# A change to a kernel

A Trainium2 kernel in raw Bass. Each change is traced through the code before it is run; then its result is given, and at the end why.

## The inputs

From the reference program:

~~~python
D_MODEL = 1024
BATCH = 1
SEQ = 128
DEPTH = 2
DEC_BATCH = 1
DEC_SEQ = 512
PAST_LEN = 128
GRID_W = 64
HEAD_DIM = 64
N_Q_HEADS = 8
N_KV_HEADS = 2
Q_PER_KV = N_Q_HEADS // N_KV_HEADS
ATTN_W = N_Q_HEADS * HEAD_DIM
KV_W = N_KV_HEADS * HEAD_DIM
WINDOW = 128
BLOCK = 128
ATTN_SCALE = 0.125
ROPE_THETA = 10000.0
NEG = -1e30
RWKV_HEADS = 4
RWKV_W = RWKV_HEADS * HEAD_DIM
DECAY_RANK = 64
ICLR_RANK = 64
GATE_RANK = 128
SHIFT_WIDTH = 3
DECAY_SCALE = 0.6065306597126334
GN_EPS = 64e-5
RWKV_IN_W = 3 * RWKV_W + GATE_RANK + 2 * DECAY_RANK + 2 * ICLR_RANK
RWKV_SPLITS = (RWKV_W, 2 * RWKV_W, 3 * RWKV_W, 3 * RWKV_W + GATE_RANK,
               3 * RWKV_W + GATE_RANK + 2 * DECAY_RANK)
FNET_GROUPS = 4
FNET_W = FNET_GROUPS * HEAD_DIM
MIX_W = ATTN_W + RWKV_W + FNET_W
IN_W = ATTN_W + 2 * KV_W + RWKV_IN_W + FNET_W
IN_SPLITS = (ATTN_W, ATTN_W + KV_W, ATTN_W + 2 * KV_W, ATTN_W + 2 * KV_W + RWKV_IN_W)
D_FF = -(-8 * D_MODEL // (3 * 256)) * 256
RMS_EPS = 1e-6
~~~

The reference program's inputs, by name, type and shape:

~~~text
x_prompt: float32 [1, 128, 1024]
x_sample: float32 [1, 512, 1024]
cache_k: float32 [1, 2, 128, 2, 64]
cache_v: float32 [1, 2, 128, 2, 64]
state_rwkv: float32 [1, 2, 2, 4, 64, 64]
c: float32 [1, 1024]
c_ctx: float32 [1024]
w_ada: float32 [2, 1024, 6144]
b_ada: float32 [2, 6144]
norm_mix_g: float32 [2, 1024]
norm_ffn_g: float32 [2, 1024]
w_in: float32 [2, 1024, 2176]
w_out: float32 [2, 1024, 1024]
attn_sink: float32 [2, 8]
rwkv_shift_w: float32 [2, 3, 1152]
rwkv_w0: float32 [2, 2, 256]
rwkv_w_up: float32 [2, 2, 64, 256]
rwkv_a0: float32 [2, 2, 256]
rwkv_a_up: float32 [2, 2, 64, 256]
rwkv_g_up: float32 [2, 128, 256]
rwkv_k_k: float32 [2, 256]
rwkv_k_a: float32 [2, 256]
rwkv_r_k: float32 [2, 4, 64]
rwkv_ln_g: float32 [2, 256]
rwkv_ln_b: float32 [2, 256]
ffn_w_in: float32 [2, 1024, 5632]
ffn_w_out: float32 [2, 2816, 1024]
norm_final_g: float32 [1024]
~~~

## The kernel

This version passes the check below. Parts that the changes do not touch are left out, as marked.

~~~python
import math
import numpy as np
import concourse.bass as bass
from concourse import mybir
from contextlib import ExitStack
D = 1024
NC_ = 128
NL = 512
T = NL + NC_
DEPTH = 2
KT = D // 128
DFF = 2816
# ... lines 13 to 27 left out
PARTS = ((0, 6), (6, 12), (12, 17), (17, 22))
HT = max(b - a for a, b in PARTS)
NPLAIN = 2
NFAST = FT - NPLAIN
FAST = [max(a, NPLAIN) - NPLAIN for a, b in PARTS]
QW = T // 4
# ... lines 34 to 36 left out
def chunk_order():
    proj = [("rw", i) for i in range(5)] + [("q", 0), ("q", 1), ("k", 0), ("v", 0), ("fn", 0), ("fn", 1)]
    order = [(0, "ada", i) for i in range(4)]
    for l in range(DEPTH):
        ahead = [(l + 1, "ada", i) for i in range(8)] if l + 1 < DEPTH else []
        order.append((l,) + proj[0])
        if l == 0:
            order += [(0, "ada", i) for i in range(4, 8)]
        ada = 8
        for now, then in zip(proj, proj[1:]):
            order.append((l,) + then)
            if now[0] == "rw" and now[1] < 4:
                order += [(l, "ada", ada), (l, "ada", ada + 1)]
                ada += 2
        order += [(l, "ada", i) for i in range(ada, 24)]
        wo = [(l, "wo", i) for i in range(4)]
        order += wo[:2] + ahead[:2] + wo[2:3] + ahead[2:4] + wo[3:] + ahead[4:6]
# ... lines 54 to 60 stand in the diff
CHUNK_AT = {c: i for i, c in enumerate(CHUNKS)}
NCHUNK = len(CHUNKS)
DMAS = {"ada": 1, "rw": 1, "q": 4, "k": 1, "v": 1, "fn": 1, "wo": 3, "f1": 2, "f2": 1}
def ready_counts():
# ... lines 65 to 72 left out
def split_units():
# ... lines 74 to 77 left out
    for i in range(NPLAIN):
        u += [(("gate", i), ("f1", i), 0, KT), (("up", i), ("f1", i), 1, KT)]
# ... lines 80 to 82 left out
UNITS = split_units()
NUNIT = len(UNITS)
UNIT_OF = {x[0]: n for n, x in enumerate(UNITS)}
NPROJ = UNIT_OF[("out", 0)]
FFN0 = UNIT_OF[("gate", 0)]
PAIR_ENDS = (1, 3, 5)
# ... lines 89 to 94 stand in the diff
    o += [("rw", m) for m in range(9)]
    def lora(kind, t):
        return [(kind, t, 0), (kind, t, 1)]
# ... lines 98 to 103 left out
    for i in range(NPLAIN):
        o += [("gate", i), ("up", i)]
# ... lines 106 to 110 left out
ITEMS = item_order()
ITEM_AT = {x: i for i, x in enumerate(ITEMS)}
POST = [(kind, t) for kind in ("mean", "var", "vinv", "g") for t in range(2)]
POST_AT = {x: i for i, x in enumerate(POST)}
NITEM = len(ITEMS)
assert NITEM % 2 == 0 and len(ITEM_AT) == NITEM
# ... lines 117 to 174 left out
def fast_pairs(part):
    a, b = PARTS[part]
    return range(FAST[part], b - NPLAIN)
# ... lines 178 to 180 left out
    def __init__(self, sem, per_layer, primed=0):
        self.sem, self.per, self.made, self.primed = sem, per_layer, 0, primed
# ... lines 183 to 185 left out
    def upto(self, l, n):
        assert l * self.per + n + self.primed > 0
        return l * self.per + n + self.primed
# ... lines 189 to 194 left out
        self.eng, self.sem, self.n = eng, sem, 0
# ... lines 196 to 201 left out
def build(nc, I, O):
# ... lines 203 to 209 left out
    with ctx:
# ... lines 211 to 235 left out
        mats = sb("mats", [128, 9, 128])
# ... lines 237 to 272 left out
        with ExitStack() as part:
            def sbp(name, shape):
                return part.enter_context(nc.sbuf_tensor(name, shape, f32r))
# ... lines 276 to 284 left out
        T_hi = sbr("T_hi", [128, KT, T])
        hid_hi = sbr("hid_hi", [128, HT, T])
# ... lines 287 to 292 left out
        UNIT_AT = [hid_hi[:, 2:6, :].rearrange("p k t -> p (k t)"), hid_lo[:, 2:6, :].rearrange("p k t -> p (k t)")]
# ... lines 294 to 296 left out
        ident, swapm, onesD, ones64, mean64 = (mats[:, i, :] for i in range(5))
# ... lines 298 to 312 left out
        rot = mixv(15366, T)
# ... lines 314 to 366 left out
        rate_sq = (e01[:, 0, :], rot)
# ... lines 368 to 376 left out
        ps = [PS[:, i, :] for i in range(8)]
# ... lines 378 to 388 left out
        def chunk_at(key):
            return side_at[SIDE.index(key)] if key in SIDE else ring[:, CHUNK_AT[key] % SLOTS, :]
        def landed(e, key):
            if key in SIDE:
                e.wait_ge(side_ready[SIDE.index(key)], 16)
            else:
                e.wait_ge(w_ready[CHUNK_AT[key] % SLOTS], READY[CHUNK_AT[key]])
        wh_ready = sig("wh_ready", NUNIT)
        wl_ready = sig("wl_ready", NUNIT, primed=4)
# ... lines 398 to 400 left out
        acc_ready = sig("acc_ready", NITEM)
# ... lines 402 to 406 left out
        sq_used = sig("sq_used", 2 * (KT - 1))
        sq_pair = sig("sq_pair", 6)
# ... lines 409 to 463 left out
        hid_sig = sig("hid_sig", NPLAIN)
# ... lines 465 to 479 left out
        def acc_item(name):
            i = ITEM_AT[name]
# ... lines 482 to 488 left out
        def taken(e, l, name):
            i = ITEM_AT[name]
# ... lines 491 to 494 left out
        def unit_weights(l, u):
            _, ck, g, nk = UNITS[u]
            raw_w = chunk_at((l,) + ck)[:, 0:2 * nk * 128].rearrange("p (k c) -> p k c", k=nk)
            if u < 2:
                flat = h_lo[:, 4 * u:4 * u + 4, :].rearrange("p k t -> p (k t)")
                parts = [flat[:, nk * 128 * i:nk * 128 * (i + 1)].rearrange("p (k c) -> p k c", k=nk) for i in range(2)]
            elif u == NPROJ:
                parts = [rows_[:, 0:2, :].rearrange("p a t -> p (a t)")[:, 0:nk * 128].rearrange("p (k c) -> p k c", k=nk)
                         for rows_ in (row_lo[:, 13:15, :], in_lo[:, 4:6, :])]
# ... lines 504 to 509 stand in the diff
                    flat = UNIT_AT[u % 2]
                else:
                    flat = F2_AT[(u - FFN0 - 2 * NPLAIN) % KT % 3]
                parts = [flat[:, nk * 128 * i:nk * 128 * (i + 1)].rearrange("p (k c) -> p k c", k=nk) for i in range(2)]
# ... lines 514 to 529 left out
        def fast_ring(l, si):
            n = CHUNK_AT[(l, "f1", si + NPLAIN)]
            return n, ring[:, n % SLOTS, :].rearrange("p (k c) -> p k c", k=KT)
        def fast_in(q):
            first, second, left, right = slice(0, 4), slice(4, 8), slice(0, TH), slice(TH, T)
            own_, k, c = {A11: (0, first, left), A12: (0, second, left), S2_: (1, second, right), S1_: (1, first, left),
                          S3_: (1, first, right), S4_: (0, second, right), A22: (1, second, left)}[q]
            hi, lo = ((h_hi, h_lo), (T_hi, T_lo))[own_]
            return hi[:, k, c], lo[:, k, c], h[:, k, c]
        KK_SUM = [ps[4][:, 128 + QW * t:128 + QW * t + QW] for t in range(2)]
# ... lines 540 to 563 left out
        def _(e):
            e.dma_start(crow[0:8, :], I["c"][0].rearrange("(a p) -> a p", p=128)).then_inc(ld_const, 16)
            e.dma_start(crow[8:16, :], I["c_ctx"].rearrange("(a p) -> a p", p=128)).then_inc(ld_const, 16)
            e.dma_start(mats[:, :, :], I["t_mats"]).then_inc(ld_const, 16)
# ... lines 568 to 579 left out
            def transform_tables(l):
                e.wait_ge(acc_ready.sem, acc_ready.upto(l, ITEM_AT[("fn", 0)] + 1))
# ... lines 582 to 592 left out
            for n, (l, kind, i) in enumerate(CHUNKS):
# ... lines 594 to 602 left out
                if n >= SLOTS:
# ... lines 604 to 606 left out
                    elif old[0] == "f1" and old[1] >= NPLAIN:
                        e.wait_ge(bl_ready.sem, bl_ready.upto(lo, 7 * (old[1] - NPLAIN + 1)))
                    else:
                        e.wait_ge(wl_ready.sem, wl_ready.upto(lo, LAST_UNIT[old] + 1))
# ... lines 611 to 618 left out
                elif kind == "rw":
                    w_ = 256 if i < 4 else 128
                    e.dma_start(dst[:, :, 0:w_], src(I["w_in"], 768 + 256 * i, w_)).then_inc(done, 16)
                elif kind == "q":
# ... lines 623 to 626 left out
                elif kind in ("k", "v", "fn"):
                    c0 = {"k": 512, "v": 640, "fn": 1920 + 128 * i}[kind]
                    e.dma_start(dst[:, :, 0:128], src(I["w_in"], c0, 128)).then_inc(done, 16)
                elif kind == "wo":
# ... lines 631 to 638 left out
                elif kind == "f1":
# ... lines 640 to 656 left out
        def _(e):
# ... lines 658 to 663 left out
            params(e, 0)
            e.wait_ge(mn_zero, 5)
            e.wait_ge(xT_ps, 11)
# ... lines 667 to 676 stand in the diff
                    e.dma_start(attmask[:, :], I["t_attmask"]).then_inc(ld_tab, 16)
                    e.dma_start(reset[:, :], I["t_reset"]).then_inc(ld_tab, 16)
                layer_before(e, l)
# ... lines 680 to 688 left out
                def bonus_weighted(t):
                    e.wait_ge(rk_raw.sem, rk_raw.upto(l, t + 1))
                    nc.gpsimd.tensor_scalar(bon[t], bon[t], par[:, PR_RK + t:PR_RK + t + 1], None,
# ... lines 692 to 698 stand in the diff
                        kind(t)
                e.wait_ge(ld_rope.sem, ld_rope.upto(l, 16))
                for r in range(5):
                    weight_low(UNIT_OF[("q", 2)] + r)
# ... lines 703 to 705 left out
                weight_low(NPROJ - 1)
# ... lines 707 to 740 left out
                def add_squares(la, which, k):
                    e.wait_ge(sq_ready.sem, sq_ready.upto(la, which * KT + k + 1))
                    nc.gpsimd.tensor_tensor(sq[:, 1, :], sq[:, 1, :], sq[:, 0, :], ADD).then_inc(sq_pair(), 1)
                for u in range(NPROJ, FFN0):
                    weight_low(u)
                    k = u - NPROJ - 2
                    if k in PAIR_ENDS:
# ... lines 748 to 754 stand in the diff
                        add_squares(l + 1, 0, k)
        @block.tensor
        def _(e):
# ... lines 758 to 772 left out
            def quarters(out, w, k, n, v):
                for c in range(4):
                    last = mm(out[32 * c:32 * c + 32, 0:QW], w, v[:, QW * c:QW * c + QW], start=(k == 0), stop=(k == n - 1))
                return last
            def spread(lat, cx, v):
                for at, n, c in ((0, QW, 0), (QW, QW, 1), (2 * QW, QW, 2), (3 * QW, NL - 3 * QW, 3), (NL, NC_, 3)):
                    w = mats[:, 5 + c, :]
                    out = cx[:, at - NL:at - NL + n] if at >= NL else lat[:, at:at + n]
                    last = mm(out, w, v[:, at - QW * c:at - QW * c + n], start=True, stop=True)
                return last
            for l in range(DEPTH):
# ... lines 784 to 787 left out
                def chunk(name, of=None):
                    key = (l if of is None else of,) + name
# ... lines 790 to 794 left out
                def norm_part(la, which, k):
# ... lines 796 to 799 left out
                    done = sq_used if k < KT - 1 else nsum_ready
                    quarters(ps[5], onesD[:, 0:32], k, KT, sq[:, k % 2, :]).then_inc(
                        done(), 1)
                def pair_part(which, k):
# ... lines 804 to 806 left out
                    if k in PAIR_ENDS:
                        e.wait_ge(sq_pair.sem, sq_pair.upto(l, (0 if which else 3) + k // 2 + 1))
                        quarters(ps[5], onesD[:, 0:32], k - 1, KT, sq[:, 1, :]).then_inc(sq_used(2), 2)
                    else:
                        norm_part(la, which, k)
                def last_part(k):
                    if k in PAIR_ENDS:
                        e.wait_ge(sq_pair.sem, sq_pair.upto(l, 3 + k // 2 + 1))
                    else:
                        e.wait_ge(sq_ready.sem, sq_ready.upto(DEPTH, k + 1))
                    if k in PAIR_ENDS or k >= KT - 2:
# ... lines 818 to 822 left out
                        last.then_inc((sq_used if k < KT - 1 else nsum_ready).sem, 2 if k in PAIR_ENDS else 1)
# ... lines 824 to 829 left out
                def warm(n, bank=6):
                    for _ in range(n):
                        mm(ps[bank][:, 0:256], ident, mats[:, 0:2, :], start=True, stop=True)
                def inverse(which):
                    lat, cx = begin(("inv", which))
                    e.wait_ge(rms_inv.sem, rms_inv.upto(l, which + 1))
# ... lines 836 to 843 stand in the diff
                    if j >= 2:
                        e.wait_ge(mrow_sb.sem, mrow_sb.upto(la, j - 1))
                    bank = ps[6 + j % 2]
                    w = [chunk(("ada", 2 * j + i), la)[:, 0:2048].rearrange("p (k c) -> p k c", k=KT) for i in range(2)]
                    for k in range(KT):
                        for c in range(4):
                            last = mm(bank[32 * c:32 * c + 32, 0:128], csil[:, k, :],
                                      w[c // 2][:, k, 128 * (c % 2):128 * (c % 2) + 128],
                                      start=(k == 0), stop=(k == KT - 1))
                    last.then_inc(ada_done(2), 2)
# ... lines 854 to 857 left out
                              ident.rearrange("p (g s) -> p g s", g=4)[:, :, 0:2], start=True, stop=True)
                    last.then_inc(mcol_ps(), 1)
                def unit(u, order, total, first=0):
# ... lines 861 to 867 stand in the diff
                    if name[0] == "out":
                        hi, lo = row_hi, row_lo
                    w_hi, w_lo = unit_weights(l, u)[2:]
                    for n, (k, p) in enumerate(order, first):
                        if u in (0, FFN0) and p == 0:
                            e.wait_ge(h_ready.sem, h_ready.upto(l, which * KT + k + 1))
                        if u in (0, FFN0) and p == 2:
# ... lines 875 to 877 left out
                        if u == NPROJ and p == 0:
                            e.wait_ge(row_high.sem, row_high.upto(l, ROW_AT[k] + 1))
                        if u == NPROJ and p == 2:
                            e.wait_ge(row_low.sem, row_low.upto(l, ROW_AT[k] + 1))
                        w = (w_lo if p == 1 else w_hi)[:, k, :]
                        v = (lo[:, ROW_LO[k], :] if lo is row_lo else lo[:, k, :]) if p == 2 else (
                            hi[k] if hi is row_hi else hi[:, k, :])
                        mm(lat[:, 0:TH], w, v[:, 0:TH], start=(n == 0), stop=(n == total - 1))
                        last = mm(cx[:, 0:TH], w, v[:, TH:T], start=(n == 0), stop=(n == total - 1))
                    if first + len(order) == total:
                        last.then_inc(acc_ready(), 1)
# ... lines 889 to 921 left out
                def small():
                    e.wait_ge(ld_prow[l], 16 * 15)
                    lat, cx = begin(("small", 0))
                    tr(lat[:, 0:NPR], prow[:, :], ident[0:NPR, 0:NPR]).then_inc(acc_ready(), 1)
                if l == 0:
# ... lines 927 to 931 left out
                    ada_rows(0, l)
# ... lines 933 to 935 left out
                    ada_rows(1, l)
                    inverse(0)
                    ada_cols(1, l)
                    warm(8)
# ... lines 940 to 946 left out
                if l > 0:
                    warm(4)
                if l > 0:
                    inverse(0)
                warm(4, 3 if l > 0 else 6)
                if l > 0:
                    first_two(0)
                else:
                    for k0 in (0, KT // 2):
# ... lines 956 to 959 left out
                        if k0 == 0:
                            ada_rows(2, l)
                            ada_rows(3, l)
# ... lines 963 to 968 left out
                ada_rows(4, l)
                for m in range(2, 9):
                    whole(UNIT_OF[("rw", m)])
                    if m % 2 == 0:
                        ada_cols(3 + m // 2, l)
                    if m % 2 == 1:
                        ada_rows(4 + m // 2, l)
                def lora_rows(kind, t):
                    which, src = {"w": (0, 7), "a": (1, 8)}[kind]
                    for d in range(2):
                        lat, cx = begin((kind, t, d))
                        both(lat, cx, lora[64 * d:64 * d + 64, which, 128 * t:128 * t + 128], 0, 1,
                             ush[64 * d:64 * d + 64, src, :]).then_inc(acc_ready(), 1)
                whole(UNIT_OF[("q", 0)])
                whole(UNIT_OF[("q", 1)])
# ... lines 984 to 986 left out
                whole(UNIT_OF[("q", 2)])
                swap(1)
                whole(UNIT_OF[("q", 3)])
                swap(2)
                whole(UNIT_OF[("k", 0)])
                swap(3)
                whole(UNIT_OF[("v", 0)])
                swap(4)
                whole(UNIT_OF[("fn", 0)])
# ... lines 996 to 1000 left out
                ada_rows(8, l)
                fn1 = [(k, 2) for k in range(KT)] + [(k, p) for k in range(KT) for p in range(2)]
                unit(UNIT_OF[("fn", 1)], fn1[:KT], 3 * KT).then_inc(lo_read(), 1)
                ada_cols(8, l)
                unit(UNIT_OF[("fn", 1)], fn1[KT:14], 3 * KT, KT)
                e.wait_ge(kk_inv.sem, kk_inv.upto(l, 2))
                for t in range(2):
                    spread(*KINV[t], rate_sq[t][:, 0:QW]).then_inc(kinv_ps(), 1)
                unit(UNIT_OF[("fn", 1)], fn1[14:20], 3 * KT, 14)
# ... lines 1010 to 1013 left out
                unit(UNIT_OF[("fn", 1)], fn1[20:], 3 * KT, 20)
# ... lines 1015 to 1021 left out
                tr(cx[:, 256:384], ckv[:, 0, :], ident).then_inc(acc_ready(), 1)
                e.wait_ge(a0_taken.sem, a0_taken.upto(l, 2))
                ada_rows(9, l)
                def ft1(t):
# ... lines 1026 to 1035 left out
                    last.then_inc(acc_ready(), 1)
                def ft2(f):
# ... lines 1038 to 1048 left out
                    mm(cx[:, 0:128], Z[:, 2, 256 * f + 128:256 * f + 256], cx_table[:, 128:256],
                       start=False, stop=True).then_inc(acc_ready(), 1)
# ... lines 1051 to 1053 left out
                ada_rows(10, l)
# ... lines 1055 to 1061 left out
                for t in range(2):
                    lat, cx = begin(("bonus", t))
                    e.wait_ge(rk_prod.sem, rk_prod.upto(l, t + 1))
                    both(lat, cx, ones64, 0, 1, bon[t]).then_inc(acc_ready(), 1)
                ft2(0)
                ft2(1)
                rows_of = (slice(0, 64), slice(64, 128))
# ... lines 1069 to 1072 left out
                def products(g, n):
# ... lines 1074 to 1076 left out
                    tiles = [(hd, rows_of[hd], rows_of[ck], rows_of[1 - ck],
                              slice(128 * t + 64 * ck, 128 * t + 64 * ck + 64)) for ck in range(2) for hd in range(2)]
# ... lines 1079 to 1085 left out
                def token_tiles(g, n):
# ... lines 1087 to 1092 left out
                    c = slice(128 * t, 128 * t + 128)
# ... lines 1094 to 1098 left out
                def score_products(m):
                    b, j = ATT[m]
                    at = 0
                    for kind, t, nt in key_runs(b):
                        w = 128 * nt
                        for g in range(2):
                            r = slice(64 * g, 64 * g + 64)
# ... lines 1106 to 1110 left out
                def attention(first, last_pair, items_before, scored, then):
# ... lines 1112 to 1147 left out
                    for m in range(first, last_pair + 2):
                        if m < last_pair and m >= first + scored:
                            scores(m)
                        if m == first == NATT_A:
                            ada_rows(11, l)
# ... lines 1153 to 1168 left out
                attention(0, NATT_A, ITEM_AT[("out", 0)], 0, 0)
# ... lines 1170 to 1177 left out
                def recurrence(first, last_group, items_before, pairs_before):
# ... lines 1179 to 1193 left out
                    for g in range(first, last_group):
# ... lines 1195 to 1223 left out
                        def sides(there, i):
                            hd, ck, cs, os = halves[i]
                            return hd, (os if there else cs), cs, slice(64 * hd, 64 * hd + 64)
# ... lines 1227 to 1329 left out
                        def quads(n):
                            p, ht, d, t = group[n]
                            e.wait_ge(ug_sb.sem, ug_sb.upto(l, base + n + 1))
                            tiles = [(rows_of[hd], hd, ps[2 * p + ck], rows_of[ck], slice(64 * hd, 64 * hd + 64))
# ... lines 1334 to 1350 left out
                        order = y_order(group)
                        for i, (p, ht, d, t, hf, ck) in enumerate(chain_steps(group)):
                            n = [q[0] for q in group].index(p)
# ... lines 1354 to 1357 left out
                            if need is None and g == CTX_GROUP:
                                e.wait_ge(ctx_zero.sem, ctx_zero.upto(l, 1))
                            elif need is None:
# ... lines 1361 to 1375 left out
                            if g in (0, 3) and i in (4, 5):
                                n = i - 4
                                assert GROUPS[g + 1][n][0] == order[n][0]
# ... lines 1379 to 1383 left out
                            if g == len(GROUPS) - 1 and i in (6, 7):
                                e.wait_ge(y_sb.sem, y_sb.upto(l, base + 2))
                                unit(NPROJ, early[2 * (i - 6):2 * (i - 5)], 3 * KT, 2 * (i - 6))
                    e.wait_ge(st_sb.sem, st_sb.upto(l, nchain[0]))
                    e.wait_ge(y_sb.sem, y_sb.upto(l, len(GROUPS[0]) * last_group))
                recurrence(0, CTX_GROUP, ITEM_AT[("out", 0)], NATT_A)
                attention(NATT_A, NATT, ITEM_AT[("out", 0)], 0, CTX_GROUP)
                recurrence(CTX_GROUP, len(GROUPS), ITEM_AT[("out", 0)], NATT)
                ahead = l + 1 if l + 1 < DEPTH else None
# ... lines 1393 to 1400 left out
                unit(NPROJ, early[in_chain:n0], 3 * KT, in_chain)
# ... lines 1402 to 1405 left out
                unit(NPROJ, early[n0:], 3 * KT, n0)
                unit(NPROJ + 1, early[:n1], 3 * KT)
                for t in range(2):
                    lat, cx = post_begin(("vinv", t))
                    e.wait_ge(var_inv.sem, var_inv.upto(l, t + 1))
                    spread(lat, cx, e01[:, t, 0:QW]).then_inc(post_ready(), 1)
                for a, b, t in ((n1, n2, 0), (n2, n3, 1), (n3, len(early), None)):
                    unit(NPROJ + 1, early[a:b], 3 * KT, a)
                    if t is not None:
# ... lines 1415 to 1418 left out
                if ahead:
                    ada_rows(0, ahead)
                unit(NPROJ, late, 3 * KT, len(early))
                unit(NPROJ + 1, late, 3 * KT, len(early))
                for m in range(2, KT):
                    unit(NPROJ + m, early + late, 3 * KT)
                    pair_part(1, m - 2)
                    if ahead and m == 3:
                        ada_cols(0, ahead)
                        ada_rows(1, ahead)
                    if ahead and m == 5:
                        ada_cols(1, ahead)
                        ada_rows(2, ahead)
# ... lines 1432 to 1442 stand in the diff
                if ahead:
                    ada_cols(3, ahead)
                for u in range(FFN0 + 2, FFN0 + 2 * NPLAIN):
                    whole(u)
                for part in range(len(PARTS)):
# ... lines 1448 to 1450 left out
                    for m in range(KT):
                        whole(UNIT_OF[("f2", m, part)])
                        if part == len(PARTS) - 1 and m > 0:
                            if ahead:
# ... lines 1455 to 1457 left out
                if ahead:
                    warm(4)
# ... lines 1460 to 1463 left out
            mm(ps[5][:, 256:260], rot[:, 0:128], mats[:, 5:9, 0], start=True, stop=True)
            mm(ps[5][:, 260:261], rot[:, 128:256], mats[:, 5, 0:1], start=True, stop=True).then_inc(rcol_ps, 1)
        @block.scalar
        def _(e):
# ... lines 1468 to 1470 left out
            for t in range(5):
                e.wait_ge(xT_ps, 2 * t + 2)
                act(x[:, 0:4, 128 * t:128 * t + 128], ps[4][:, :].rearrange("p (k t) -> p k t", k=4),
# ... lines 1474 to 1481 stand in the diff
            def norm_root(l, which):
                e.wait_ge(nsum_ready.sem, nsum_ready.upto(l, which + 1))
                act(rot[:, 0:QW], ps[5][:, 0:QW], ACT.Sqrt, bias=eps[:, 0:1]).then_inc(
# ... lines 1485 to 1511 left out
            for l in range(DEPTH):
                def ready(name):
                    i, lat, cx = acc_item(name)
                    e.wait_ge(acc_ready.sem, acc_ready.upto(l, i + 1))
                    return acc_free[i % 2], lat, cx
                layer_before(e, l)
                if l == 0:
                    for k in range(0, KT, 2):
                        if k >= 2:
                            e.wait_ge(sq_used.sem, sq_used.upto(0, k - 1))
# ... lines 1522 to 1528 left out
                def weight_high(u, of=None):
                    name = UNITS[u][0]
                    if name[0] == "f2":
                        _, m, part = name
                        if m == 0:
                            e.wait_ge(bl_ready.sem, bl_ready.upto(l, 7 * fast_pairs(part)[-1] + S4_ + 1))
                        elif m < 3:
# ... lines 1536 to 1542 stand in the diff
                    act(hi, raw_w, ACT.Copy).then_inc(wh_ready(), 1)
                if l == 0:
                    weight_high(0)
                    weight_high(1)
# ... lines 1547 to 1549 left out
                    norm_high(l, 0)
                e.wait_ge(pads_zero.sem, pads_zero.upto(l, 1))
                def ada_rows(j, la):
                    e.wait_ge(ada_done.sem, ada_done.upto(la, 2 * j + 2))
# ... lines 1554 to 1560 stand in the diff
                    act(raw[:, m % 2, 1:TH + 1], lat[:, 0:TH], ACT.Copy)
                    act(raw[:, m % 2, TH + 1:NL + 1], cx[:, 0:NL - TH], ACT.Copy)
                    act(raw[:, m % 2, NL + 2:T + 2], cx[:, NL - TH:TH], ACT.Copy)
                    w1 = par[:, PR_SHIFT + 9 + m:PR_SHIFT + 10 + m]
                    act(ush[:, m, 0:TH], lat[:, 0:TH], ACT.Copy, scale=w1)
                    act(ush[:, m, TH:T], cx[:, 0:TH], ACT.Copy, scale=w1).then_inc(free(), 1)
                    if m % 2 == 1:
                        ada_rows(4 + m // 2, l)
# ... lines 1569 to 1582 left out
                for r, name in enumerate((("q", 0), ("q", 1), ("q", 2), ("q", 3), ("k", 0))):
                    weight_high(UNIT_OF[name] + 2)
# ... lines 1585 to 1600 left out
                weight_high(UNIT_OF[("v", 0)] + 2)
# ... lines 1602 to 1618 left out
                for t in range(2):
                    act(rate_sq[t][:, 0:QW], KK_SUM[t], ACT.Sqrt, bias=eps[:, 1:2]).then_inc(kk_root(), 1)
                ada_rows(8, l)
# ... lines 1622 to 1660 left out
                ada_rows(9, l)
                lora_sigmoid("w", 1)
                lora_sigmoid("a", 1)
                ada_rows(10, l)
# ... lines 1665 to 1674 left out
                def attention(first, last_pair):
# ... lines 1676 to 1692 left out
                    for m in range(first, last_pair + 1):
                        if m < last_pair:
                            pexp(m)
                        if m == first == NATT_A:
                            ada_rows(11, l)
# ... lines 1698 to 1702 left out
                def recurrence(first, last_group):
                    for g in range(first, last_group):
# ... lines 1705 to 1730 left out
                        def left_copy(rnd, n):
# ... lines 1732 to 1738 left out
                            elif rnd <= 3:
                                act((None, W_, W1)[rnd - 1][p], ps[2 * p][:, 0:128].rearrange("p (h t) -> p h t", h=2),
                                    ACT.Copy).then_inc(left_sb(), 1)
                            elif rnd <= 5:
# ... lines 1743 to 1763 left out
                        if g == 3:
                            row_split(ROW_EARLY[2])
                            row_split(ROW_EARLY[3])
                            weight_high(NPROJ)
# ... lines 1768 to 1771 left out
                weight_high(NPROJ + 1)
                weight_high(NPROJ + 2)
# ... lines 1774 to 1776 left out
                for t in range(2):
                    i, lat, cx = post_item(("var", t))
                    e.wait_ge(post_ready.sem, post_ready.upto(l, i + 1))
                    act(e01[:, t, 0:QW], lat[:, 0:QW], ACT.Sqrt, bias=eps[:, 2:3]).then_inc(post_free[i % 2](), 1)
                ahead = l + 1 if l + 1 < DEPTH else None
                for t in range(2):
                    post_taken(e, l, ("g", t))
                    row_split(4 + t)
                if ahead:
                    ada_rows(0, ahead)
# ... lines 1787 to 1807 stand in the diff
                    if i > 0:
                        e.wait_ge(hid_split.sem, hid_split.upto(l, i))
                    act(tmp[:, 0:TH], lat[:, 0:TH], ACT.Silu)
# ... lines 1811 to 1816 stand in the diff
                    n, hi, lo = fast_slot(si, q)
                    part = part_of(si)
                    if n >= 5:
                        e.wait_ge(sp_done.sem, sp_done.upto(l, 7 * si + q - 4))
                    elif part == 0 and n > 0:
                        e.wait_ge(acc_ready.sem, acc_ready.upto(l, ITEM_AT[("gate" if n < 3 else "up", 1)] + 1))
                    elif part > 0 and n < 2:
                        e.wait_ge(sp_done.sem, sp_done.upto(l, 7 * si))
                    elif part > 0:
                        e.wait_ge(acc_ready.sem, acc_ready.upto(l, ITEM_AT[("f2", 5 if n == 2 else 7, part - 1)] + 1))
                    n_ring, raw_b = fast_raw(l, si, q)
                    if n_ring is None:
# ... lines 1829 to 1843 left out
                    act(hid_hi[:, tile, TH:T], E2, ACT.Copy).then_inc(hid_high(), 1)
                def left_or_right_silu(si, n, v):
                    e.wait_ge(ps_taken.sem, ps_taken.upto(l, 4 * si + n))
                    if si == 0:
# ... lines 1848 to 1854 stand in the diff
                gate_silu(1)
                block_high(0, 1)
                block_high(0, 2)
# ... lines 1858 to 1860 left out
                for part in range(len(PARTS)):
                    f2 = UNIT_OF[("f2", 0, part)]
                    final = part == len(PARTS) - 1
                    for si in fast_pairs(part):
                        ends = si == fast_pairs(part)[-1]
                        own_x, tile = ps[6 + si % 2], si + NPLAIN - PARTS[part][0]
# ... lines 1867 to 1876 left out
                        e.wait_ge(hid_split.sem, hid_split.upto(l, NPLAIN + si))
# ... lines 1878 to 1881 left out
                        if ends:
                            weight_high(f2)
# ... lines 1884 to 1888 left out
                    weight_high(f2 + 1)
                    if final:
                        load_root_table()
                    for m in range(KT):
                        if m + 2 < KT:
                            weight_high(f2 + m + 2)
                        elif final and ahead:
                            weight_high(m + 2 - KT, ahead)
# ... lines 1897 to 1902 stand in the diff
            e.wait_ge(nsum_ready.sem, nsum_ready.upto(DEPTH, 1))
            act(rot[:, 0:256], ps[5][:, 0:256], ACT.Sqrt, bias=eps[:, 0:1]).then_inc(root_done.sem, 1)
            e.wait_ge(rcol_sb, 1)
# ... lines 1906 to 1909 left out
        def _(e):
# ... lines 1911 to 1926 left out
            def gains(l, which, part=0):
                k = slice(0, KT) if which else slice(4 * part, 4 * part + 4)
# ... lines 1929 to 1942 left out
            def norm_inverse(l, which):
                e.wait_ge(root_done.sem, root_done.upto(l, which + 1))
                V.reciprocal(rot[:, 0:QW], rot[:, 0:QW]).then_inc(rms_inv(), 1)
            def first_scale(tiles):
                lat, cx = FIRST_INV
                e.wait_ge(acc_ready.sem, acc_ready.upto(0, ITEM_AT[("inv", 0)] + 1))
# ... lines 1949 to 1961 left out
            def norm_apply(l, which):
# ... lines 1963 to 1981 left out
                e.wait_ge(acc_ready.sem, acc_ready.upto(l, i + 1))
# ... lines 1983 to 2001 left out
            for k in range(1, KT, 2):
                if k >= 2:
                    e.wait_ge(sq_used.sem, sq_used.upto(0, k - 1))
# ... lines 2005 to 2007 left out
            for l in range(DEPTH):
                def ready(name):
                    i, lat, cx = acc_item(name)
                    e.wait_ge(acc_ready.sem, acc_ready.upto(l, i + 1))
# ... lines 2012 to 2018 left out
                if l == 0:
# ... lines 2020 to 2028 left out
                    e.wait_ge(acc_ready.sem, acc_ready.upto(l, ITEM_AT[("inv", 0)] + 1))
                    e.sem_inc(acc_free[ITEM_AT[("inv", 0)] % 2](), 1)
# ... lines 2031 to 2051 left out
                def rope_row(r):
# ... lines 2053 to 2055 left out
                    V.tensor_tensor(rot[:, 0:NL], ps[6 + r % 2], rope[:, 1, :], MUL).then_inc(swap_read(), 1)
                    e.wait_ge(swap_read.sem, swap_read.upto(l, r + 1))
                    e.wait_ge(rot_cos.sem, rot_cos.upto(l, r + 1))
                    V.tensor_tensor(dst, dst, rot[:, 0:NL], ADD).then_inc(rot_done(), 1)
                def chunks(v):
                    return v.rearrange("p a (c t) -> p (a c) t", t=CH)
                def prep(t, step):
# ... lines 2063 to 2073 left out
                    elif step == "backward":
                        own.after(V.tensor_tensor_scan(sums[:, 1, :], reset[:, :], rates[:, 1, :], 0.0, MUL, ADD))
                    elif step == 1:
# ... lines 2077 to 2080 left out
                    elif step == 2:
                        own.after(V.tensor_copy(mid_[:, 1, :].unsqueeze(2), c1[:, :, 32:33]))
                    elif step == 3:
# ... lines 2084 to 2086 left out
                    elif step == 4:
                        own.after(V.tensor_tensor(mid_[:, 1, :], mid_[:, 1, :], end_[:, 1, :], ADD))
                        V.tensor_tensor(end_, end_, mid_, SUB).then_inc(cum_ready(), 1)
                    elif step == 5:
# ... lines 2091 to 2096 left out
                    elif step == 6:
                        own.after(V.tensor_scalar(k_, a_, par[:, PR_KA + t:PR_KA + t + 1], omka[:, t:t + 1], MUL, ADD))
                    elif step == 7:
                        own.after(V.tensor_tensor(k_, k_, ush[:, 2 + t:3 + t, :].to_broadcast([128, 2, T]), MUL))
                    elif step == 8:
                        own.after(V.tensor_tensor(a_, a_, H[:, 4:6, :], MUL))
                    elif step == 9:
                        own.after(V.tensor_tensor(H[:, K_:K_ + 2, :], H[:, 4:6, :], k_, MUL))
                    elif step == 10:
# ... lines 2106 to 2109 left out
                    elif step == 11:
                        for d, (to, of, at, edge) in enumerate(((slice(1, CH), slice(0, CH - 1), slice(1, CH), 0),
                                                                (slice(0, CH - 1), slice(1, CH), slice(0, CH - 1), CH - 1))):
                            out = H[:, A_ + d, :].rearrange("p (c t) -> p c t", t=CH)
                            full = H[:, R_ + d, :].rearrange("p (c t) -> p c t", t=CH)
                            V.tensor_tensor(out[:, :, to], full[:, :, of], by_chunk[:, :, at], MUL)
                            own.after(V.tensor_tensor(out[:, :, edge:edge + 1], back[:, d, :].unsqueeze(2),
                                                      by_chunk[:, :, edge:edge + 1], MUL))
                    elif step == 12:
                        V.tensor_tensor(H[:, R_:R_ + 2, :], H[:, R_:R_ + 2, :],
                                        ush[:, t:t + 1, :].to_broadcast([128, 2, T]), MUL).then_inc(ar_done(), 1)
                def rate_inverse(t):
                    e.wait_ge(kk_root.sem, kk_root.upto(l, t + 1))
                    V.reciprocal(rate_sq[t][:, 0:QW], rate_sq[t][:, 0:QW]).then_inc(kk_inv(), 1)
# ... lines 2124 to 2222 left out
                def recurrence(first, last_group):
                    for g in range(first, last_group):
# ... lines 2225 to 2237 left out
                        def right_copy(rnd, n):
# ... lines 2239 to 2246 left out
                            elif rnd in (2, 6):
# ... lines 2248 to 2254 left out
                        for rnd in range(2, 7):
# ... lines 2256 to 2265 left out
                            elif g == 3:
                                row_lower(ROW_EARLY[0])
                            elif g == 4:
# ... lines 2269 to 2273 left out
                        elif g == 3:
                            row_lower(ROW_EARLY[1])
                        elif g == 4:
                            row_lower(ROW_EARLY[3])
                            row_lower(ROW_EARLY[4])
                        def chain_factors(n):
                            p, ht, d, t = group[n]
                            e.wait_ge(qmn_ps.sem, qmn_ps.upto(l, base + n + 1))
                            c = slice(128 * t, 128 * t + 128)
# ... lines 2283 to 2292 left out
                        order = y_order(group)
                        steps = chain_steps(group)
                        nseen = 0
                        for i, (p, ht, d, t, hf, ck) in enumerate(steps):
                            if i in factors_at(g):
                                chain_factors(factors_at(g)[i])
                            if needs_state(ck, d):
                                slot, need = PLAN[(ht, g, d, ck)]
                                e.wait_ge(st_ps.sem, st_ps.upto(l, nchain[0] + 1))
                                e.wait_ge(qmn_sb.sem, qmn_sb.upto(l, base + [q[0] for q in group].index(p) + 1))
# ... lines 2303 to 2308 left out
                            n, (p, ht, d, t) = nseen, order[nseen]
                            nseen += 1
                            e.wait_ge(y_ps.sem, y_ps.upto(l, base + n + 1))
                            c = slice(128 * t, 128 * t + 128)
# ... lines 2313 to 2338 left out
                for t in range(2):
                    y = ush[:, 2 + t, :]
                    post_taken(e, l, ("var", t))
                    V.reciprocal(e01[:, t, 0:QW], e01[:, t, 0:QW]).then_inc(var_inv(), 1)
# ... lines 2343 to 2358 left out
                def turned(k):
                    e.wait_ge(ld_grow, 16)
                    e.wait_ge(xo_ps, k + 1)
                    c = slice(128 * k, 128 * k + 128)
# ... lines 2363 to 2381 left out
                def plain_up(i):
                    taken(e, l, ("gate", i))
                    free, lat, cx = ready(("up", i))
                    V.tensor_tensor(tmp[:, 0:TH], tmp[:, 0:TH], lat[:, 0:TH], MUL)
                    V.tensor_tensor(tmp[:, TH:T], tmp[:, TH:T], cx[:, 0:TH], MUL).then_inc(free(), 1)
                    taken(e, l, ("up", i))
# ... lines 2388 to 2453 left out
                for part in range(len(PARTS)):
                    for si in fast_pairs(part):
                        own_x, tile = ps[6 + si % 2], si + NPLAIN - PARTS[part][0]
# ... lines 2457 to 2502 left out
def tables():
    out = {}
    p = np.arange(128)
    mats = np.zeros((128, 9, 128), np.float32)
    mats[p, 0, p] = 1.0
    mats[p, 1, p ^ 16] = 1.0
    mats[:, 2, :] = 1.0 / D
    same_head = (p[:, None] // HD) == (p[None, :] // HD)
    mats[:, 3, :] = same_head
    mats[:, 4, :] = same_head / float(HD)
    for c in range(4):
        mats[32 * c, 5 + c, 0:HD] = 1.0
        mats[32 * c + 16, 5 + c, HD:128] = 1.0
    out["t_mats"] = mats
# ... lines 2517 to 2537 left out
    for g in range(2):
        o = slice(HD * g, HD * g + HD)
# ... lines 2540 to 2565 left out
    arrays, I, O = {}, {}, {}
# ... lines 2567 to 2569 left out
        I[name] = nc.dram_tensor("in_" + name, a.shape, f32, kind="ExternalInput").ap()
# ... lines 2571 to 2575 left out
~~~

## The check

Each version is built for the chip and then run in the instruction-level simulator with its race detector on. The run must end, and the outputs must be finite and agree with the reference within bounds. A version can fail by a data race, a semaphore race, a deadlock, NaN or inf, wrong values, a read of memory that it has not written, or a refusal by the build. The simulator fills memory that was never written with NaN and refuses most reads of bytes that still belong to an earlier tile. The race detector takes semaphore waits and drains, with what follows from them, as order. Queue order serves between TensorE's matmuls and transposes, except in the row-tile case below; on another engine it does not order a compute instruction's write after an earlier compute instruction's read, whatever the distance. It also counts as data races, when nothing orders them, two engines on one PSUM bank and 32-partition quadrant, reads included; two matmuls from different row tiles of one tiling mode into one bank and quadrant; and two Pool instructions in which different Q7 cores both read or both write the same 16 partitions, the cores being counted from each operand's start partition. A wait on an engine's compute instruction covers its earlier compute instructions. Most reads of SBUF or PSUM bytes last written under another tensor's name are refused, padding included.

## Change 1, to the kernel above

~~~diff
--- before.py
+++ after.py
@@ -54,7 +54,7 @@
         ffn = []
         for part, (a, b) in enumerate(PARTS):
             ffn += [(l, "f1", i) for i in range(a, b)] + [(l, "f2", 4 * part + m) for m in range(KT // 2)]
-        order += ffn[:1] + ahead[6:] + ffn[1:]
+        order += ffn[:2] + ahead[6:] + ffn[2:]
     return order
 SIDE = ((0, "rw", 0), (0, "ada", 4))
 CHUNKS = [c for c in chunk_order() if c not in SIDE]
@@ -89,6 +89,8 @@
 ROW_EARLY, ROW_LATE = (0, 1, 2, 3, 6, 7), (4, 5)
 ROW_AT = {k: n for n, k in enumerate(ROW_EARLY + ROW_LATE)}
 ROW_LO = {0: 9, 1: 10, 2: 11, 3: 12, 4: 2, 5: 3, 6: 15, 7: 16}
+FIRST_SPLITS = (FFN0 + 1, FFN0, FFN0 + 3, FFN0 + 2)
+SPLIT_AT = {u: FFN0 + FIRST_SPLITS.index(u) if u in FIRST_SPLITS else u for u in range(NUNIT)}
 LAST_UNIT = {x[1]: n for n, x in enumerate(UNITS)}
 def item_order():
     o = [("small", 0), ("inv", 0)]
@@ -504,6 +506,8 @@
             else:
                 if u < NPROJ:
                     flat = (win0, win1)[u % 2].rearrange("p i c -> p (i c)")
+                elif u == FFN0 + 1:
+                    flat = T_hi.rearrange("p k t -> p (k t)")[:, 2688:4736]
                 elif u == FFN0 + 2:
                     flat = wsplit
                 elif u < FFN0 + 2 * NPLAIN:
@@ -667,10 +671,10 @@
             for l in range(DEPTH):
                 def weight_low(u):
                     _, raw_w, hi, lo = unit_weights(l, u)
-                    e.wait_ge(wh_ready.sem, wh_ready.upto(l, u + 1))
+                    e.wait_ge(wh_ready.sem, wh_ready.upto(l, SPLIT_AT[u] + 1))
                     nc.gpsimd.tensor_tensor(lo, raw_w, hi, SUB).then_inc(wl_ready(), 1)
-                weight_low(0)
-                weight_low(1)
+                for u in range(2 if l == 0 else 4):
+                    weight_low(u)
                 if l == 0:
                     e.dma_start(masks[:, :, :], I["t_masks"]).then_inc(ld_tab, 16)
                     e.dma_start(near[:, :, :, :], I["t_near"]).then_inc(ld_tab, 16)
@@ -692,7 +696,7 @@
                                             MUL).then_inc(rk_prod(), 1)
                 between = {UNIT_OF[("rw", 7)]: (rate_raw, 0), UNIT_OF[("rw", 8)]: (rate_raw, 1),
                            UNIT_OF[("q", 0)]: (bonus_raw, 0), UNIT_OF[("q", 1)]: (bonus_raw, 1)}
-                for u in range(2, UNIT_OF[("q", 2)]):
+                for u in range(2 if l == 0 else 4, UNIT_OF[("q", 2)]):
                     weight_low(u)
                     if u in between:
                         kind, t = between[u]
@@ -748,7 +752,9 @@
                         add_squares(l, 1, k)
                 e.wait_ge(fin_st.sem, fin_st.upto(l, 128))
                 e.wait_ge(kv_stored.sem, kv_stored.upto(l, 32))
-                for u in range(FFN0, NUNIT):
+                for u in FIRST_SPLITS:
+                    weight_low(u)
+                for u in range(FFN0 + 2 * NPLAIN, NUNIT):
                     weight_low(u)
                     k = u - (NUNIT - KT) - 2
                     if k in PAIR_ENDS:
@@ -836,8 +842,9 @@
                     if l == 0 and which == 0:
                         spread(*FIRST_INV, rot[:, 0:QW]).then_inc(acc_ready(), 1)
                         return
-                    for c in range(4):
-                        last = mm(ps[5 + c // 2][:, QW * (c % 2):QW * (c % 2) + QW], mats[:, 5 + c, :], rot[:, 0:QW],
+                    for c in (0, 2, 1, 3):
+                        r = slice(64 * (c // 2), 64 * (c // 2) + 64)
+                        last = mm(ps[5 + c // 2][:, QW * (c % 2):QW * (c % 2) + QW], mats[r, 5 + c, :], rot[r, 0:QW],
                                   start=True, stop=True)
                     last.then_inc(acc_ready(), 1)
                 def ada_rows(j, la):
@@ -861,7 +868,7 @@
                     name, ck, g, nk = UNITS[u]
                     if first == 0:
                         begin(name)
-                        e.wait_ge(wl_ready.sem, wl_ready.upto(l, u + 1))
+                        e.wait_ge(wl_ready.sem, wl_ready.upto(l, SPLIT_AT[u] + 1))
                     i, lat, cx = acc_item(name)
                     which = 0 if u < NPROJ else 1
                     hi, lo = ((in_hi, in_lo) if which == 0 else (h_hi, h_lo)) if name[0] != "f2" else (hid_hi, hid_lo)
@@ -1432,11 +1439,14 @@
                 pair_part(1, KT - 2)
                 if ahead:
                     ada_cols(2, ahead)
-                    ada_rows(3, ahead)
+                    warm(2)
                 else:
                     warm(4)
                 pair_part(1, KT - 1)
-                warm(3)
+                if ahead:
+                    ada_rows(3, ahead)
+                else:
+                    warm(3)
                 inverse(1)
                 warm(4, 3)
                 first_two(FFN0)
@@ -1474,8 +1484,11 @@
                     ACT.Copy).then_inc(xT_sb[0], 1)
             e.wait_ge(mn_zero, 5)
             def norm_square(l, which, k):
-                if k >= 2:
-                    e.wait_ge(sq_used.sem, sq_used.upto(l, which * (KT - 1) + k - 1))
+                if k % 2:
+                    if k >= 2:
+                        e.wait_ge(sq_used.sem, sq_used.upto(l, which * (KT - 1) + k - 1))
+                elif k >= 2:
+                    e.wait_ge(sq_pair.sem, sq_pair.upto(l if which else l - 1, (0 if which else 3) + k // 2))
                 act(sq[:, k % 2, :], x[:, k, :], ACT.Square).then_inc(sq_ready() if l < DEPTH else sq_ready.sem, 1)
             def load_root_table():
                 act(root_table[:, :], eps[:, 0:1], ACT.Sqrt)
@@ -1536,7 +1549,10 @@
                             e.wait_ge(sp_done.sem, sp_done.upto(l, 7 * (fast_pairs(part)[-1] + 1)))
                         else:
                             e.wait_ge(acc_ready.sem, acc_ready.upto(l, ITEM_AT[("f2", m - 3, part)] + 1))
-                    elif u >= 2 and u not in (NPROJ + 2, FFN0 + 2):
+                    elif u in FIRST_SPLITS:
+                        k = KT - 3 if u == FFN0 + 1 else KT - 2
+                        e.wait_ge(acc_ready.sem, acc_ready.upto(l, ITEM_AT[("out", k)] + 1))
+                    elif u >= 2 and u != NPROJ + 2 and of is None:
                         e.wait_ge(acc_ready.sem, acc_ready.upto(l, ITEM_AT[UNITS[u - 2][0]] + 1))
                     key, raw_w, hi, lo = unit_weights(l if of is None else of, u)
                     landed(e, key)
@@ -1554,7 +1570,8 @@
                     e.wait_ge(mcol_ps.sem, mcol_ps.upto(la, j))
                     act(mrow[:, :], ps[6 + j % 2][:, 0:128], ACT.Copy).then_inc(mrow_sb(), 1)
                 for m in range(9):
-                    weight_high(m + 2)
+                    if l == 0 or m >= 2:
+                        weight_high(m + 2)
                     free, lat, cx = ready(("rw", m))
                     if m >= 2:
                         e.wait_ge(conv_out.sem, conv_out.upto(l, m - 1))
@@ -1787,21 +1804,22 @@
                 for k in range(KT):
                     if 0 < k and k + 2 < KT:
                         weight_high(NPROJ + k + 2)
-                    elif k == KT - 1:
-                        weight_high(FFN0)
+                    elif k == KT - 2:
+                        weight_high(FIRST_SPLITS[0])
                     taken(e, l, ("out", k))
                     norm_square(l, 1, k)
+                    if k == KT - 2:
+                        for u in FIRST_SPLITS[1:]:
+                            weight_high(u)
                     if ahead and k in (3, 5):
                         ada_rows(k // 2, ahead)
                 e.wait_ge(fin_st.sem, fin_st.upto(l, 128))
                 norm_root(l, 1)
                 act(root_table[:, :], eps[:, 0:1], ACT.Silu)
-                weight_high(FFN0 + 1)
                 if ahead:
                     ada_rows(3, ahead)
                 e.wait_ge(kv_stored.sem, kv_stored.upto(l, 32))
                 norm_high(l, 1)
-                weight_high(FFN0 + 2)
                 def gate_silu(i):
                     i_, lat, cx = acc_item(("gate", i))
                     e.wait_ge(acc_ready.sem, acc_ready.upto(l, i_ + 1))
@@ -1811,6 +1829,7 @@
                     act(tmp[:, TH:T], cx[:, 0:TH], ACT.Silu).then_inc(hid_sig(), 1)
                 def sum_high(q):
                     hi, lo, full = fast_in(q)
+                    e.wait_ge(acc_ready.sem, acc_ready.upto(l, ITEM_AT[("up", 0)] + 1))
                     e.wait_ge(t_sum.sem, t_sum.upto(l, 4))
                     act(hi, full, ACT.Copy).then_inc(t_high(), 1)
                 def block_high(si, q):
@@ -1848,7 +1867,6 @@
                         e.wait_ge(hid_split.sem, hid_split.upto(l, NPLAIN))
                     act(v, v, ACT.Silu).then_inc(g_sig(), 1)
                 gate_silu(0)
-                weight_high(FFN0 + 3)
                 block_high(0, 0)
                 sum_high(S2_)
                 sum_high(S1_)
@@ -1897,6 +1915,8 @@
                         if final:
                             taken(e, l, ("f2", m, part))
                             norm_square(l + 1, 0, m)
+                        if final and ahead and m >= KT - 2:
+                            weight_high(m + 4 - KT, ahead)
                     if not final:
                         for n in range(5):
                             block_high(FAST[part + 1], n)
~~~

### Trace

1. The hunks in order.
 - `chunk_order`: `("f1", 1)` moves ahead of the last two `ada` chunks.
 - `FIRST_SPLITS`/`SPLIT_AT`: new split order for FFN0..FFN0+3.
 - `unit_weights`: FFN0+1 moves to `T_hi` flat 2688:4736.
 - Pool `weight_low`: waits by `SPLIT_AT`; units 0 to 3 first when l > 0; FIRST_SPLITS order.
 - PE `inverse`: four matmuls on 64-row halves, banks 5 and 6.
 - PE `unit`: `wl_ready` by `SPLIT_AT`.
 - PE `ada_rows(3, ahead)` moves behind `pair_part(1, KT - 1)`; `warm` moves.
 - Scalar `norm_square`: even k waits on `sq_pair`.
 - Scalar `weight_high`: new waits for FIRST_SPLITS; none when `of` is given.
 - Scalar: `weight_high(m + 2)` skipped for m < 2 when l > 0; FFN splits move into the out loop; `sum_high` gets a wait; `weight_high(FFN0 + 3)` leaves its old place; `weight_high(m + 4 - KT, ahead)` is added.

2. Chunk order. The tail is wo0, wo1, a0, a1, wo2, a2, a3, wo3, a4, a5, f1_0, f1_1, a6, a7. Could f1_1 or a7 wait for something not yet released? f1_1 waits on an older chunk than before. a7 moves to the place f1_1 held, and its PE user moves later. `SLOTS` is left out. With any value of at least 2, f1_1's predecessor is a5 or older, and PE consumes a5 in `ada_rows(2, ahead)`, before the last `out` units. No cycle shows. The release of f1_0 by `LAST_UNIT[old] + 1` = FFN0+2 counts both of its splits in either order.

3. `SPLIT_AT`. FIRST_SPLITS is (FFN0+1, FFN0, FFN0+3, FFN0+2), so SPLIT_AT maps FFN0 to FFN0+1, FFN0+1 to FFN0, FFN0+2 to FFN0+3, FFN0+3 to FFN0+2. Scalar starts with `weight_high(FIRST_SPLITS[0])` and then `FIRST_SPLITS[1:]`; Pool uses the same order. PE's unit FFN0 waits for `wl_ready` FFN0+2, the second split. The counts agree.

4. `inverse`. `mats` plane 5+c is nonzero at rows 32c and 32c+16: c = 0, 1 lie in rows 0:64, c = 2, 3 in 64:128. Halving the contraction loses nothing. Do two row tiles meet in one bank? c = 0, 1 write `ps[5]` and c = 2, 3 write `ps[6]`, so each 64-row tile has its own bank. The Trainium skill's TensorE page says MATMULs complete in program order, so the increment on c = 3 covers the other three.

5. `norm_square`, even k. The old tenant of `sq[:, 0, :]` is square k-2, which Pool reads in the add at k-1. For which = 1, k = 2 waits for 1, k = 6 for 3: the adds at 1, 3, 5. For which = 0 at l = 1, `upto(0, 3 + k // 2)` gives 4, 5, 6, following the three of the second norm. These match `sq_pair` per layer 6. Closed.

6. FFN split buffers. Which buffer does each unit take, and who read it last? In `unit_weights`, `elif u < FFN0 + 2 * NPLAIN: flat = UNIT_AT[u % 2]` serves the out units other than NPROJ, and also FFN0 and FFN0+3. The split loop `weight_high(NPROJ + k + 2)` with k + 2 < KT ends at NPROJ+7, the last of the eight out units, so FFN0 = NPROJ+8.
 - FFN0 shares its parity with FFN0-2, out 6. Its wait is `ITEM_AT[("out", KT - 2)] + 1`, out 6. Closed.
 - FFN0+3 shares its parity with FFN0-1, out 7. Its wait comes from `k = KT - 3 if u == FFN0 + 1 else KT - 2`, so it too waits only for out 6.

7. Does anything else hold FFN0+3 back until out 7 has been multiplied? In the Scalar loop at k = 6: `weight_high(FFN0+1)`, `taken(e, l, ("out", 6))`, `norm_square(l, 1, 6)`, then FFN0, FFN0+3, FFN0+2. `taken` for out 7 comes one trip later. `landed` for f1_1 can at most depend on a `wl_ready` count or on `ada` work, through the ring; a `wl_ready` count for wo3 shows that Pool formed out 7's low part, not that PE has read it.
 PE's `for m in range(2, KT)` issues unit NPROJ+7 after unit NPROJ+6: 24 pairs of matmuls reading `w_hi` and `w_lo` out of `UNIT_AT[1]`. The increment for out 6 is on its last matmul, before those 24 pairs. So Scalar's `act(hi, raw_w, ACT.Copy)` for FFN0+3 writes `UNIT_AT[1]` with out 7's reads unordered against it.

8. Did the older code cover this? There FFN0+1 was the next tenant of `UNIT_AT[1]`, and its wait was on `UNITS[u - 2]`, out 7; FFN0+3 then waited on FFN0+1. The change moved FFN0+1 to `T_hi` and left its successor in `UNIT_AT[1]` with the wait for out 6. The wait for the buffer's real last reader is gone. This happens in both layers.

9. First splits of the next layer. In the last part, trip m = 6 calls `weight_high(0, ahead)` and, at its end, `weight_high(2, ahead)`; trip m = 7 calls 1, then 3. The order of increments of `wh_ready` is 0, 2, 1, 3. Pool's loop runs 0, 1, 2, 3 with `SPLIT_AT[u] = u`, so `weight_low(1)` waits for count 2, which is reached when unit 2 is done. It then reads `hi` of unit 1 in `h_lo[:, 4:8]`, which Scalar has not yet written. A second unordered pair, at layer 1.

10. `T_hi` for FFN0+1. 2688 to 4736 is 2048 elements, inside 8 × 640 = 5120. `sum_high` writes `T_hi` later, and the added wait on `("up", 0)` covers PE's last read of that region. Other earlier uses of the region are in left-out lines.

11. Weighing. No cycle of waits appears, operands are legal, and the sizes fit. The fault of steps 6 to 8 comes first, in layer 0, and is a missing order whatever the timing; step 9 gives another of the same class in layer 1. Wrong values could follow, but the race detector would object to the accesses themselves. The forecast is a data race on SBUF, first expected between Scalar's split of FFN0+3 and TensorE's reads for out 7.

Verdict before the run: it fails with a data race (chance of passing: 4 in 100).

### Result

The version failed with a data race.

~~~text
RaceCondition: Single-core race (core 0)
WRITE(hid_hi) without proper synchronization with prior op READ(hid_hi) which is PE instruction #4203, but this WRITE is only synchronized with PE instructions through #4197.
Prior Instruction I-5979 :  PE Matmult out=[dt.float32@PS_set+1024:[[4096, 128], [1, 320]]] in=[dt.float32r@row_lo_set+6080:[[10880, 128], [1, 320]], dt.float32r@hid_hi_set+1280:[[3840, 128], [1, 128]]] start_tensor_calc=False stop_tensor_calc=False tile_size=(128, 128) tile_position=(0, 0) 
Current Instruction I-18495 : ACT Activation wait:S[w_ready0]>=288 out=[dt.float32r@hid_hi_set+1280:[[3840, 128], [1, 1024]]] in=[dt.float32@ring_set+128:[[8192, 128], [256, 8], [1, 128]], 0, 1, 0] func=ActivationFunctionType.Copy  update:S[wh_ready]++1
~~~

## Trying a fix

Steps 6 to 8 found this. The ACT write to `hid_hi_set+1280` is the split of FFN0+3; PE #4203 reads out 7's weights there. FFN0+3 is unit 28, so the buffer is `UNIT_AT[0]`, not 1. Step 9's split order is repaired too.

~~~diff
--- before.py
+++ after.py
@@ -1551,5 +1551,5 @@
                             e.wait_ge(acc_ready.sem, acc_ready.upto(l, ITEM_AT[("f2", m - 3, part)] + 1))
                     elif u in FIRST_SPLITS:
-                        k = KT - 3 if u == FFN0 + 1 else KT - 2
+                        k = {FFN0 + 1: KT - 3, FFN0 + 3: KT - 1}.get(u, KT - 2)
                         e.wait_ge(acc_ready.sem, acc_ready.upto(l, ITEM_AT[("out", k)] + 1))
                     elif u >= 2 and u != NPROJ + 2 and of is None:
@@ -1916,6 +1916,7 @@
                             taken(e, l, ("f2", m, part))
                             norm_square(l + 1, 0, m)
-                        if final and ahead and m >= KT - 2:
-                            weight_high(m + 4 - KT, ahead)
+                        if final and ahead and m == KT - 1:
+                            weight_high(2, ahead)
+                            weight_high(3, ahead)
                     if not final:
                         for n in range(5):
~~~

FFN0+3 now waits for out 7, the last reader of its buffer. TensorE can finish out 7 without Scalar's later work, so no cycle should arise. The next layer's splits run 0, 1, 2, 3, matching Pool's counts. The main risk is the unprinted earlier uses of `T_hi`, `wsplit` and the next layer's windows, now written earlier, and of block slot 0, whose indirect wait on `("up", 0)` moved. Chance of passing: 64 in 100.

The patched version passed the check.

The run confirms both hunks together: the split of FFN0+3 waits for out 7, and the next layer's splits run 0, 1, 2, 3. Neither hunk was run alone, and the patched version was not run on a chip. The first cures the fault. Unlike in change 1 as first run, FFN0+2, issued after FFN0+3, now also waits for out 7; the second gives up splitting unit 2 ahead of unit 1. The forecast's risks rested on left-out lines.

## Why change 1 failed

The rule comes from the Trainium skill's architecture page: engines run in parallel and synchronize only through semaphores, so a write over weights needs a wait that covers TensorE's last read of them. Before the change that wait was FFN0+1's, on out 7, and FFN0+3 followed FFN0+1 in the same slot.

The second fault's rule: a count names a number of increments, not a unit. Pool's wait for two finished splits covers unit 1 only if Scalar finishes 0 and 1 first.

A chip could be harmed too: nothing makes the copy wait for out 7's matmuls, so TensorE may multiply out 7 with `up` weights.

The trace in hindsight. Steps 6 to 8 reached the cause, but steps 7 and 8 call the buffer "`UNIT_AT[1]`". With 9 + 4 + 1 + 1 + 2 = 17 units before the out units, NPROJ is 17 and FFN0 is 25, so FFN0+3 = 28 and out 7 = 24 take `UNIT_AT[0]`.

Step 9's second fault stands in the code; the first run ended on the other one, so no run shows it alone.

Steps 2 and 10 rested partly on left-out lines (`SLOTS`, earlier users of `T_hi`); the patched version's run clears them for the simulator only.

To carry over. When one unit of an alternating two-buffer scheme moves to another buffer, recompute for each remaining unit who last read its slot, and check that its wait covers that reader; where splits are counted by one semaphore, compare producer order with consumer order.
